# A change to a kernel

A Trainium2 kernel in Tile for eight cores. Each change is traced through the code before it is run; then its result is given, and at the end why.

## The inputs

From the reference program:

~~~python
D_MODEL = 1024
BATCH = 1
SEQ = 512
DEPTH = 2
HEAD_DIM = 64
ROPE_THETA = 10000.0
LN_EPS = 1e-5
A_HEADS = 8
MOBA_BLOCK = 256
MOBA_TOPK = 3
MOBA_Q_CHUNK = 32
B_HEADS = 8
B_KV_HEADS = 2
SWA_WINDOW = 128
C_HEADS = 8
C_NOPE_DIM = 64
C_ROPE_DIM = 32
C_V_DIM = 64
C_KV_LATENT = 128
IDX_HEADS = 8
IDX_DIM = 32
DSA_TOPK = 256
DSA_Q_CHUNK = 128
D_HEADS = 8
SB_Q_BLOCK = 128
MIX_WIDTH = A_HEADS * HEAD_DIM + B_HEADS * HEAD_DIM
EVEN_SIZES = (A_HEADS * HEAD_DIM, A_HEADS * HEAD_DIM, A_HEADS * HEAD_DIM,
              B_HEADS * HEAD_DIM, B_KV_HEADS * HEAD_DIM, B_KV_HEADS * HEAD_DIM, MIX_WIDTH)
ODD_SIZES = (C_HEADS * C_NOPE_DIM, C_HEADS * C_ROPE_DIM, C_KV_LATENT, C_ROPE_DIM,
             IDX_HEADS * IDX_DIM, IDX_DIM, IDX_HEADS,
             D_HEADS * HEAD_DIM, D_HEADS * HEAD_DIM, D_HEADS * HEAD_DIM, MIX_WIDTH)
EVEN_IN = sum(EVEN_SIZES)
ODD_IN = sum(ODD_SIZES)
DEEPNORM_ALPHA = (2 * DEPTH) ** 0.25
DEEPNORM_BETA = (8 * DEPTH) ** -0.25
def setup_float32(seed: int = 0) -> dict:
    key = jax.random.key(0)
    ks = jax.random.split(key, 13)
    n_even = (DEPTH + 1) // 2
    n_odd = DEPTH // 2
    def nrm(k, shape, s):
        return jax.random.normal(k, shape, jnp.float32) * s
    return {
        'x': nrm(ks[0], (BATCH, SEQ, D_MODEL), 1.0),
        'c': nrm(ks[1], (BATCH, D_MODEL), 1.0),
        'w_ada': nrm(ks[2], (DEPTH, D_MODEL, 3 * D_MODEL), 0.1 * D_MODEL ** -0.5),
        'b_ada': nrm(ks[3], (DEPTH, 3 * D_MODEL), 0.01),
        'w_in_even': nrm(ks[4], (n_even, D_MODEL, EVEN_IN), D_MODEL ** -0.5),
        'sink_logits': nrm(ks[5], (n_even, B_HEADS), 1.0),
        'w_in_odd': nrm(ks[6], (n_odd, D_MODEL, ODD_IN), D_MODEL ** -0.5),
        'kv_norm_g': 1.0 + nrm(ks[7], (n_odd, C_KV_LATENT), 0.02),
        'w_uk': nrm(ks[8], (n_odd, C_HEADS, C_KV_LATENT, C_NOPE_DIM), C_KV_LATENT ** -0.5),
        'w_uv': nrm(ks[9], (n_odd, C_HEADS, C_KV_LATENT, C_V_DIM), C_KV_LATENT ** -0.5),
        'w_out': nrm(ks[10], (DEPTH, MIX_WIDTH, D_MODEL), MIX_WIDTH ** -0.5 * DEEPNORM_BETA),
        'ln_g': 1.0 + nrm(ks[11], (DEPTH, D_MODEL), 0.02),
        'ln_b': nrm(ks[12], (DEPTH, D_MODEL), 0.02),
    }
def setup_float32(seed=0):
    import zlib
    import numpy as np
    out = dict(_drawn_inputs(seed))
    spreads = {}
    factors = {'b_ada': 8.0, 'sink_logits': 8.0, 'kv_norm_g': 8.0, 'w_uk': 2.813}
    for name, (base, spread) in spreads.items():
        noise = np.random.default_rng([zlib.crc32(name.encode()), seed]).standard_normal(out[name].shape)
        drawn = base * np.exp(spread * noise) if base else spread * noise
        out[name] = __import__('jax').numpy.asarray(drawn.astype(out[name].dtype))
    for name, factor in factors.items():
        out[name] = (out[name] * factor).astype(out[name].dtype)
    return out
def setup_inputs():
    return {k: jnp.asarray(v).astype(jnp.bfloat16) for k, v in setup_float32(0).items()}
~~~

## The kernel

This version passes the check below. Parts that the changes do not touch are left out, as marked.

~~~python
import ml_dtypes
import numpy as np
import concourse.bass as bass
from concourse import mybir
ACT = mybir.ActivationFunctionType
ALU = mybir.AluOpType
AX = mybir.AxisListType
BF = mybir.dt.bfloat16
FH = mybir.dt.float16
F32 = mybir.dt.float32
CORES = ("core_a", "core_b", "hbm")
ALPHA = 4.0 ** 0.25
EPS = 1e-5
BIG = 1e9
def input_shard_spec():
    return {
        "w_ada": (None, None, CORES),
        "b_ada": (None, CORES),
        "sink_logits": (None, CORES),
    }
def _tables():
    t = {}
# ... lines 23 to 44 left out
    sb = np.where(q >= k, -BIG, 0.0)
# ... lines 46 to 67 left out
    cols.append(np.tile(np.arange(1, 9), (128, 1)))
# ... lines 69 to 72 left out
def kernel(tc, ins, outs):
    nc = tc.nc
    RG = [list(range(8))]
    tb = {n: nc.inline_tensor(np.ascontiguousarray(a), name="tb_" + n) for n, a in _tables().items()}
    pid = nc.sync.partition_id()
    V, S, T, P = nc.vector, nc.scalar, nc.tensor, nc.gpsimd
    SYNC = mybir.DependencyInfo(mybir.DependencyClass.Sync, mybir.DependencyReason.DATA)
    with (
        tc.sbuf_pool(name="k", bufs=1) as kp,
        tc.sbuf_pool(name="w", bufs=2) as wp,
        tc.psum_pool(name="pm", bufs=4) as pm,
        tc.psum_pool(name="pt", bufs=2) as pt,
        tc.psum_pool(name="po", bufs=1) as po,
        tc.psum_pool(name="pd", bufs=1) as pd,
    ):
        S.preload_act_table_set("natural_log_exp_and_others")
        gates = []
        def dma(out, in_):
            d = nc.sync.dma_start(out=out, in_=in_)
            for g in gates:
                tc.add_manual_dep(d.ins, g.ins.name, SYNC, reason="order of the loads")
            return d
        def gate_loads(*insts):
            gates[:] = list(insts)
        def sb(shape, dt, name, tag=None):
            return kp.tile(shape, dt, name=name, tag=tag or name)
# ... lines 99 to 107 left out
        cc = cc_cm.__enter__()
        def bcast(out, in_, sem, **kw):
            inc = cc.remote_dma_broadcast_einops(out, in_, remote_sem=cc.sems[sem], **kw)
            cc.wait_inc(cc.sems[sem], inc, acquire=[out])
        rows0 = sb([16, 128], BF, "rows0")
        dma(out=rows0[0:8, :], in_=ins["c"][0].rearrange("(k p) -> k p", p=128))
        dma(out=rows0[8:14, :], in_=ins["b_ada"].rearrange("l (j p) -> (l j) p", p=128))
        identt = sb([128, 128], BF, "ident")
        dma(out=identt[:], in_=tb["ident"][:])
# ... lines 117 to 124 left out
        for hf in range(2):
            dma(out=xs[:, :, 512 * hf:512 * hf + 512], in_=xv[:, :, 512 * hf:512 * hf + 512])
        ones = sb([128, 512], BF, "ones")
        V.memset(ones[:], 1.0)
        mones = sb([128, 128], BF, "mones")
        P.memset(mones[:], -1.0)
        eps = sb([128, 1], F32, "eps")
        V.memset(eps[:], EPS)
        def warm(rhs, n):
            dmy = pd.tile([128, 512], F32, name="dmy", tag="dmy")
            for _ in range(n):
                T.matmul(dmy[:, 0:rhs.shape[1]], lhsT=ones[0:rhs.shape[0], 0:128], rhs=rhs, start=True, stop=True)
        def silu_parts(cl, w, nm, p1=128):
            e = wp.tile([128, w], F32, name="e" + nm, tag="e%d" % w)
            S.activation(e[0:p1, :], cl, ACT.Exp, scale=-1.0)
            S.activation(e[0:p1, :], e[0:p1, :], ACT.Ln, bias=1.0)
            s = wp.tile([128, w], FH, name="s" + nm, tag="s%d" % w)
            S.activation(s[0:p1, :], e[0:p1, :], ACT.Exp, scale=-1.0)
            return s
        E = mybir.EngineType
        man = tc.manual_schedule(engines={E.PE, E.DVE, E.Activation, E.Pool})
        man.__enter__()
        warm(ones[:], 6)
        pr0 = pt.tile([128, 16], BF, name="pr0", tag="t")
        T.transpose(pr0[:, 0:14], rows0[0:14, :], ident[0:14, 0:14])
# ... lines 150 to 156 left out
        def ada_send(l, recv, sem):
            ps = pt.tile([128, 4], F32, name="pada", tag="t")
            for j in range(3):
                for k in range(8):
                    T.matmul(ps[:, j:j + 1], lhsT=wada[l][:, k, 128 * j:128 * j + 128], rhs=cond[:, k:k + 1], start=(k == 0), stop=(k == 7))
            pay = sb([128, 3], F32, "adapay%d" % l)
            last = V.tensor_tensor(pay[:], ps[:, 0:3], r0[:, 8 + 3 * l:11 + 3 * l], ALU.add)
            bcast(recv[:], pay[:], sem, repeat="R p f -> S p R f")
            return last
        def ada_mod(l, recv):
            mod = recv[:].rearrange("p a b -> p (a b)")
            sc1 = sb([128, 8], F32, "sc1_%d" % l)
            V.tensor_scalar(sc1[:], mod[:, 8:16], 1.0, None, ALU.add)
            g1 = sb([128, 8], F32, "g1_%d" % l)
            V.tensor_scalar(g1[:], mod[:, 16:24], 1.0, None, ALU.add)
            return mod[:, 0:8], sc1, g1
        warm(ones[:], 5)
        sent0 = ada_send(0, recv0, 0)
        gate_loads(sent0)
# ... lines 176 to 181 left out
        dma(out=wq[:, :, 0:64], in_=we[:, :, bass.ds(pid * 64, 64)])
        dma(out=wq[:, :, 64:128], in_=we[:, :, bass.ds(pid * 64 + 1536, 64)])
        dma(out=wk[:, :, 0:64], in_=we[:, :, bass.ds(pid * 64 + 512, 64)])
        dma(out=wk[:, :, 64:128], in_=we[:, :, bass.ds(kvg * 64 + 2048, 64)])
        c0 = sb([128, 384], BF, "c0")
        dma(out=c0[:], in_=tb["c0"][:])
        rope64 = sb([128, 1024], FH, "rope64")
        dma(out=rope64[:], in_=tb["rope64"][:])
        snk = sb([1, 1], BF, "snk")
        dma(out=snk[:], in_=ins["sink_logits"][:, :])
        dma(out=wg[:, :, 0:64], in_=we[:, :, bass.ds(pid * 64 + 2304, 64)])
        dma(out=wg[:, :, 64:128], in_=we[:, :, bass.ds(pid * 64 + 2816, 64)])
        dma(out=wv[:, :, 0:64], in_=we[:, :, bass.ds(pid * 64 + 1024, 64)])
        dma(out=wv[:, :, 64:128], in_=we[:, :, bass.ds(kvg * 64 + 2176, 64)])
# ... lines 196 to 199 left out
        dma(out=rows1[0:8, :], in_=ins["ln_g"][0].rearrange("(k p) -> k p", p=128))
        dma(out=rows1[8:16, :], in_=ins["ln_b"][0].rearrange("(k p) -> k p", p=128))
        dma(out=rows1[16:17, :], in_=ins["kv_norm_g"][:, :])
        dma(out=wada[1], in_=wav[1])
        wi = ins["w_in_odd"][0].rearrange("(k p) d -> p k d", p=128)
        OQN, OQR, OCKV, OCKR, OIQ, OIK, OIW, ODQ, ODK, ODV, OG = np.cumsum([0, 512, 256, 128, 32, 256, 32, 8, 512, 512, 512]).tolist()
        c1 = sb([128, 678], BF, "c1")
        dma(out=c1[:], in_=tb["c1"][:])
        w_ik1 = sb([128, 8, 32], BF, "w_ik1")
        dma(out=w_ik1[:], in_=wi[:, :, OIK:OIK + 32])
        own32 = sb([128, 128], F32, "own32")
        dma(out=own32[:], in_=tb["own32"][bass.ds(pid * 128, 128), :])
        wo0 = sb([128, 8, 1024], BF, "wo0", "wo0")
        for hf in range(2):
            dma(out=wo0[64 * hf:64 * hf + 64, :, :], in_=ins["w_out"][0][512 * hf:512 * hf + 512, :].rearrange("(r p) f -> p r f", p=64))
        swap64 = c0[:, 0:128]
        caus = c0[:, 128:256]
        prevm = c0[:, 256:384]
        swap32 = c1[:, 0:128]
        sbm = c1[:, 128:256]
        negtri = c1[:, 256:384]
        sel = c1[:, 384:512]
# ... lines 222 to 224 left out
        blk4 = c1[:, 674:678]
        identh = sb([128, 128], FH, "identh")
        P.tensor_copy(identh[:], ident)
        lnones = sb([128, 128], FH, "lnones")
        P.memset(lnones[:], 1.0 / 1024)
# ... lines 230 to 236 left out
        pxs = []
        warm(ones[:], 4)
        for kk in range(4):
            px = pm.tile([128, 2, 512], BF, name="px", tag="mm")
# ... lines 241 to 245 left out
            if kk == 1:
                warm(ones[:], 3)
        warm(xs[:, 3, 512:1024], 2)
        sh0, sc0, g0 = ada_mod(0, recv0)
        hT = sb([128, 8, 512], FH, "hT")
        for k in range(8):
            px, u = pxs[k // 2], k % 2
            if k in (1, 4, 6):
                S.activation(hT[:, k, :], px[:, u, :], ACT.Identity, bias=sh0[:, k:k + 1], scale=sc0[:, k:k + 1])
            else:
                V.tensor_scalar(hT[:, k, :], px[:, u, :], sc0[:, k:k + 1], sh0[:, k:k + 1], ALU.mult, ALU.add)
        def proj(w, M, rhs_of, name):
            ps = pm.tile([128, 512], F32, name=name, tag="mm")
            for k in range(8):
                T.matmul(ps[0:M, :], lhsT=w[:, k, 0:M], rhs=rhs_of(k), start=(k == 0), stop=(k == 7))
            return ps
        def rope(out, ps, swap, cos, sin, nm):
            raw = wp.tile([128, 512], FH, name="raw" + nm)
            S.copy(raw[:], ps[:])
            sw = pt.tile([128, 512], F32, name="sw" + nm, tag="t")
            T.matmul(sw[:], lhsT=swap, rhs=raw[:], start=True, stop=True)
            t1 = wp.tile([128, 512], FH, name="t1" + nm)
            V.tensor_tensor(t1[:], raw[:], cos, ALU.mult)
            t2 = wp.tile([128, 512], FH, name="t2" + nm)
            V.tensor_tensor(t2[:], sw[:], sin, ALU.mult)
            V.tensor_tensor(out, t1[:], t2[:], ALU.add)
        def gate_silu(ps, nm, p1=128):
            cl = wp.tile([128, 512], FH, name="cl" + nm, tag="clg")
            V.tensor_scalar(cl[0:p1, :], ps[0:p1, :], -40.0, None, ALU.max)
            s = silu_parts(cl[0:p1, :], 512, nm, p1)
            g = sb([128, 512], FH, "gate" + nm)
            V.tensor_tensor(g[0:p1, :], cl[0:p1, :], s[0:p1, :], ALU.mult)
            return g
# ... lines 279 to 282 left out
        def rope_a(ps):
            raw = wp.tile([128, 512], FH, name="rawa")
            S.copy(raw[:], ps[:])
            return raw
        def rope_b(raw):
            sw = pt.tile([128, 512], F32, name="swa", tag="t")
            T.matmul(sw[:], lhsT=swap64, rhs=raw[:], start=True, stop=True)
            return sw
        ropet = sb([128, 4, 512], FH, "ropet", "zc")
        def rope_c(o, raw, sw, i):
            V.tensor_tensor(ropet[:, i, :], raw[:], cos, ALU.mult)
            V.tensor_tensor(ropet[:, i + 1, :], sw[:], sin, ALU.mult)
            V.tensor_tensor(o, ropet[:, i, :], ropet[:, i + 1, :], ALU.add)
# ... lines 296 to 299 left out
        pk = pm.tile([128, 512], F32, name="pk", tag="mm")
# ... lines 301 to 308 left out
        pg = pd.tile([128, 512], F32, name="pg", tag="dmy")
# ... lines 310 to 314 left out
        clg = wp.tile([128, 512], FH, name="cl0", tag="clg")
        V.tensor_scalar(clg[:], pg[:], -40.0, None, ALU.max)
        eg0 = wp.tile([128, 512], F32, name="eg0", tag="e512")
        S.activation(eg0[:], clg[:], ACT.Exp, scale=-1.0)
        psv = pd.tile([128, 4, 128], F32, name="psv", tag="dmy")
        def psv_mm(t):
            for k in range(8):
                T.matmul(psv[:, t, :], lhsT=hT[:, k, 128 * t:128 * t + 128], rhs=wv[:, k, :], start=(k == 0), stop=(k == 7))
        def gated(oT, src, gate, t, p0, p1):
            return V.tensor_tensor(
                oT[p0:p1, 4 * (t % 2):4 * (t % 2) + 4, t // 2, :],
                src.rearrange("p (s b) -> p s b", b=32),
                gate[p0:p1, 128 * t:128 * t + 128].rearrange("p (s b) -> p s b", b=32),
                ALU.mult,
            )
        A = [dict() for _ in range(4)]
        sm_ = sb([128, 8], F32, "sm_")
        def f_S(t):
            d = A[t]
            q0 = 128 * t
            nA = q0 + 128
            k0 = max(0, q0 - 128)
            nB = nA - k0
            d.update(nA=nA, nB=nB, k0=k0)
            sA = d["sA"] = po.tile([128, 512], F32, name="sA1", tag="o") if t == 1 else pm.tile([128, 512], F32, name="sA", tag="mm")
            T.matmul(sA[:, 0:nA], lhsT=qT[0:64, q0:q0 + 128], rhs=kT[0:64, 0:nA], start=True, stop=False)
            T.matmul(sA[:, q0:nA], lhsT=ident, rhs=caus, start=False, stop=True)
            sB = d["sB"] = pt.tile([128, 512], F32, name="sB1", tag="t") if t == 1 else pm.tile([128, 512], F32, name="sB", tag="mm")
            T.matmul(sB[:, nB:nB + 1], lhsT=ones[0:1, 0:128], rhs=snk8[:], start=True, stop=True)
            T.matmul(sB[:, 0:nB], lhsT=qT[64:128, q0:q0 + 128], rhs=kT[64:128, k0:nA], start=True, stop=False)
            if t > 0:
                T.matmul(sB[:, 0:128], lhsT=ident, rhs=prevm, start=False, stop=False)
            T.matmul(sB[:, nB - 128:nB], lhsT=ident, rhs=caus, start=False, stop=True)
        def f_MX(t):
            d = A[t]
            mx = sb([128, 2], F32, "mx%d" % t)
            nb = d["nb"] = sb([128, 2], F32, "nb%d" % t)
            V.tensor_reduce(mx[:, 0:1], d["sA"][:, 0:d["nA"]], AX.X, ALU.max)
            V.tensor_reduce(mx[:, 1:2], d["sB"][:, 0:d["nB"] + 1], AX.X, ALU.max)
            V.tensor_scalar(nb[:], mx[:], -0.125, None, ALU.mult)
        def f_EX(t):
            d = A[t]
            nA, nB, nb = d["nA"], d["nB"], d["nb"]
            pe = d["pe"] = sb([128, nA + nB + 2], FH, "pe%d" % t)
            sm = sm_[:, 2 * t:2 * t + 2]
            S.activation(pe[:, 0:nA], d["sA"][:, 0:nA], ACT.Exp, bias=nb[:, 0:1], scale=0.125, accum_out=sm[:, 0:1])
            S.activation(pe[:, nA:nA + nB + 1], d["sB"][:, 0:nB + 1], ACT.Exp, bias=nb[:, 1:2], scale=0.125, accum_out=sm[:, 1:2])
        def f_TP(t):
            d = A[t]
            pT = d["pT"] = pt.tile([128, 6, 128], FH, name="pT", tag="t")
            for j in range((d["nA"] + d["nB"]) // 128):
                T.transpose(pT[:, j, :], d["pe"][:, 128 * j:128 * j + 128], identh[:])
        def f_EV(t, act=False):
            d = A[t]
            ja, jb = d["nA"] // 128, (d["nA"] + d["nB"]) // 128
            pTs = d["pTs"] = sb([128, jb, 128], FH, "pTs%d" % t)
            (S.copy if act else V.tensor_copy)(pTs[:], d["pT"][:, 0:jb, :])
            d.update(ja=ja, jb=jb)
        def f_PV(t):
            d = A[t]
            ja, jb = d["ja"], d["jb"]
            oo = d["oo"] = pm.tile([128, 2, 64], F32, name="oo", tag="mm")
            for j in range(ja, jb):
                T.matmul(oo[:, 1, :], lhsT=d["pTs"][:, j, :], rhs=vv[:, d["k0"] // 128 + j - ja, 64:128], start=(j == ja), stop=(j == jb - 1))
            for j in range(ja):
                T.matmul(oo[:, 0, :], lhsT=d["pTs"][:, j, :], rhs=vv[:, j, 0:64], start=(j == 0), stop=(j == ja - 1))
        def f_RN(t):
            d = A[t]
            on = d["on"] = sb([128, 2, 64], FH, "on%d" % t)
            V.tensor_tensor(on[:], d["oo"][:], rc[:, 2 * t:2 * t + 2].unsqueeze(2).to_broadcast([128, 2, 64]), ALU.mult)
        def f_TO(t):
            T.transpose(ot[:, t, :], A[t]["on"][:].rearrange("p a b -> p (a b)"), identh[:])
        def f_GT(t):
            return gated(oT0, ot[:, t, :], gate0, t, 0, 128)
        f_S(3)
        psv_mm(0)
        f_S(2)
        psv_mm(1)
        f_S(1)
        f_MX(3)
        f_EX(3)
        f_MX(2)
        f_EX(2)
        f_MX(1)
        f_EX(1)
        f_TP(3)
        f_EV(3)
        psv_mm(2)
        f_S(0)
        f_MX(0)
        f_EX(0)
        f_TP(2)
        f_EV(2)
        psv_mm(3)
        S.copy(vv[:], psv[:])
        f_TP(1)
        f_EV(1)
        f_PV(3)
        f_TP(0)
        f_EV(0)
        rc = sb([128, 8], F32, "rc")
        V.reciprocal(rc[:], sm_[:])
        f_PV(2)
        f_PV(1)
        f_PV(0)
        S.activation(eg0[:], eg0[:], ACT.Ln, bias=1.0)
        sg0 = wp.tile([128, 512], FH, name="sg0", tag="s512")
        S.activation(sg0[:], eg0[:], ACT.Exp, scale=-1.0)
        ot = po.tile([128, 4, 128], FH, name="ot", tag="o")
        for t in (3, 2, 1, 0):
            f_RN(t)
            f_TO(t)
# ... lines 427 to 432 left out
        self_ = sb([64, 128], F32, "self")
        P.tensor_copy(self_[:], sel[0:64, :])
        w_ik = sb([128, 8, 4, 32], BF, "w_ik")
        P.tensor_copy(w_ik[:], w_ik1[:].unsqueeze(2).to_broadcast([128, 8, 4, 32]))
        bcast(oR0[:], oT0[:].rearrange("p s a b -> p s (a b)"), 1, rearrange="R p S f -> S p R f")
        gate_loads(lastg)
        w_iq1 = sb([128, 8, 256], BF, "w_iq1")
        dma(out=w_iq1[:], in_=wi[:, :, OIQ:OIQ + 256])
        w_iw = sb([128, 8, 8], BF, "w_iw")
        dma(out=w_iw[:], in_=wi[:, :, OIW:OIW + 8])
        w_ckr1 = sb([128, 8, 32], BF, "w_ckr1")
        dma(out=w_ckr1[:], in_=wi[:, :, OCKR:OCKR + 32])
        w_ckv = sb([128, 8, 128], BF, "w_ckv")
        dma(out=w_ckv[:], in_=wi[:, :, OCKV:OCKV + 128])
        cm = sb([128, 512], BF, "cm")
        dma(out=cm[:], in_=tb["cm"][bass.ds(pid * 128, 128), :])
        ks = sb([128, 15], F32, "ks")
        dma(out=ks[:], in_=tb["ks"][:])
        w_cqn = sb([128, 8, 512], BF, "w_cqn", "wada")
        dma(out=w_cqn[:], in_=wi[:, :, OQN:OQN + 512])
        w_cqr = sb([128, 8, 256], BF, "w_cqr")
        dma(out=w_cqr[:], in_=wi[:, :, OQR:OQR + 256])
        pr1 = pt.tile([128, 32], BF, name="pr1", tag="t")
        T.transpose(pr1[:, 0:17], rows1[0:17, :], ident[0:17, 0:17])
        r1 = sb([128, 17], F32, "r1")
        V.tensor_copy(r1[:], pr1[:, 0:17])
        pxo = pt.tile([128, 8, 64], BF, name="pxo", tag="t")
# ... lines 460 to 465 left out
        w_iq = sb([128, 8, 4, 2, 64], BF, "w_iq")
        w_iqv = w_iq1[:].rearrange("p k (u c) -> p k u c", u=4)
        for d in range(2):
            P.tensor_copy(w_iq[:, :, :, d, :], w_iqv)
        gbc = sb([128, 8, 64], FH, "gbc")
        mod1g = recv0b[:].rearrange("p a b -> p (a b)")[:, 16:24]
        P.tensor_copy(gbc[:], mod1g.unsqueeze(2).to_broadcast([128, 8, 64]))
        zz = sb([128, 8, 2, 64], FH, "zz")
        z32 = sb([128, 8, 64], F32, "z32")
        ypss = []
        for k in range(8):
            if k % 2 == 0:
                yps = pm.tile([128, 2, 64], F32, name="yps", tag="mm")
# ... lines 479 to 481 left out
        st = pt.tile([128, 2, 64], F32, name="st", tag="t")
        for i in range(4):
            c = slice(2 * i, 2 * i + 2)
            for k in range(2 * i, 2 * i + 2):
                V.scalar_tensor_tensor(z32[:, k, :], ypss[i][:, k % 2, :], g0[:, k:k + 1], ax0[:, k, :], ALU.mult, ALU.add)
            (V.tensor_copy if i == 3 else S.copy)(zz[:, c, 0, :], z32[:, c, :])
            S.activation(zz[:, c, 1, :], z32[:, c, :], ACT.Square, scale=1.0 / 16)
            for k in range(2 * i, 2 * i + 2):
                T.matmul(st[:].rearrange("p a b -> p (a b)"), lhsT=lnones[:], rhs=zz[:, k, :, :].rearrange("p a b -> p (a b)"), start=(k == 0), stop=(k == 7))
        warm(wo0[:, 0, 0:512], 14)
        def rstd_of(out, var):
            S.activation(out, var, ACT.Ln, bias=eps[:])
            S.activation(out, out, ACT.Exp, scale=-0.5)
        sh1, sc1, g1 = ada_mod(1, recv0b)
# ... lines 496 to 528 left out
        def hr_send(hf):
            bcast(hR[hf][:], hL[:, 4 * hf:4 * hf + 4, :].rearrange("p k (a b) -> p k a b", a=2), 3 + 5 * hf, repeat="R p k a b -> S p k a R b")
# ... lines 531 to 535 left out
        p1 = pm.tile([128, 64], F32, name="p1", tag="mm")
        p2 = pm.tile([128, 4, 64], F32, name="p2", tag="mm")
        def proj_half(out, lhs_of, hl):
            for k in range(8):
                T.matmul(out, lhsT=lhs_of(k), rhs=hs[hl][:, k, :], start=(hl == 0 and k == 0), stop=(hl == 1 and k == 7))
        def ro_a(ps, n, nm, dt=F32):
            raw = sb([128, n, 64], dt, "raw" + nm)
            S.copy(raw[:], ps)
            return raw
        def ro_b(raw, n, nm, dt=F32):
            sw = pt.tile([128, n, 64], F32, name="sw" + nm, tag="t")
            T.matmul(sw[:].rearrange("p a b -> p (a b)"), lhsT=(swap32f[:] if dt == F32 else swap32), rhs=raw[:].rearrange("p a b -> p (a b)"), start=True, stop=True)
            return sw
        def ro_c1(raw, n, nm, dt=F32):
            t1 = sb([128, n, 64], dt, "t1" + nm)
            V.tensor_tensor(t1[:], raw[:], own32[:, 0:64].unsqueeze(1).to_broadcast([128, n, 64]), ALU.mult)
            return t1
        def ro_c2(t1, sw, n, nm, dt=F32, out=None):
            t2 = sb([128, n, 64], dt, "t2" + nm)
            V.tensor_tensor(t2[:], sw[:], own32[:, 64:128].unsqueeze(1).to_broadcast([128, n, 64]), ALU.mult)
            V.tensor_tensor(t1[:] if out is None else out, t1[:], t2[:], ALU.add)
        def w_iq_of(u):
            return lambda k: w_iq[:, k, u, :, :].rearrange("p d c -> p (d c)")
# ... lines 559 to 582 left out
        piq = pt.tile([64, 8], F32, name="piq", tag="t")
# ... lines 584 to 589 left out
        p1b = pm.tile([128, 2, 64], F32, name="p1b", tag="mm")
        for k in range(8):
            T.matmul(p1b[:, 0, :], lhsT=w_ckv[:, k, :], rhs=hL[:, k, :], start=(k == 0), stop=(k == 7))
        piw = pt.tile([128, 8], F32, name="piw", tag="t")
# ... lines 594 to 596 left out
        pcq = pd.tile([128, 6, 64], F32, name="pcq", tag="dmy")
        def cq_r(u):
            for k in range(8):
                T.matmul(pcq[:, 4 + u, :], lhsT=w_cqr[:, k, 128 * u:128 * u + 128], rhs=hL[:, k, :], start=(k == 0), stop=(k == 7))
        def cq_n(u):
            for k in range(8):
                T.matmul(pcq[:, u, :], lhsT=w_cqn[:, k, 128 * u:128 * u + 128], rhs=hL[:, k, :], start=(k == 0), stop=(k == 7))
        cq_r(0)
        cq_r(1)
        psc = po.tile([128, 512], F32, name="psc", tag="o")
# ... lines 607 to 610 left out
        def iq_add(c):
            n = c.stop - c.start
            V.tensor_tensor(t2q[:, c], sq1[:, c], own32[:, 64:128].unsqueeze(1).to_broadcast([128, n, 64]), ALU.mult)
            V.tensor_tensor(tq1[:, c], tq1[:, c], t2q[:, c], ALU.add)
            V.tensor_copy(iqh[64:128, c], tq1[64:128, c])
            for j in range(2):
                S.copy(bd[32 * j:32 * j + 32, c, j, :], tq1[32 * j:32 * j + 32, c])
        def iq_low(c):
            for j in range(2):
                r_ = slice(64 + 32 * j, 96 + 32 * j)
                V.tensor_tensor(bd[r_, c, j, :], tq1[r_, c], iqh[r_, c], ALU.subtract)
# ... lines 622 to 644 left out
        def flat(ap):
            return ap.rearrange("p a r b -> p (a r b)")
# ... lines 647 to 650 left out
        h1 = [flat(hR[k // 4][:, k % 4]) for k in range(8)]
        rls = []
        rlt = sb([128, 8, 512], FH, "rlt", "hT")
        def sc_qk(u):
            pr = pm.tile([128, 512], F32, name="prel", tag="mm")
            T.matmul(pr[:], lhsT=bd[:, u].rearrange("p h q -> p (h q)"), rhs=ikT, start=True, stop=False)
            T.matmul(pr[:], lhsT=bd[0:64, u].rearrange("p h q -> p (h q)"), rhs=ikT2[0:64, :], start=False, stop=True)
            rl, rl2 = rlt[:, u, :], rlt[:, 4 + u, :]
            S.activation(rl, pr[:], ACT.Relu)
            V.scalar_tensor_tensor(rl2, pr[:], 0.0, rl, ALU.max, ALU.subtract)
            rls.append((rl, rl2))
        def sc_hi(u):
            T.matmul(psc[:], lhsT=ssel[:, 0, u, :], rhs=rls[u][0], start=(u == 0), stop=False)
        def sc_lo(u):
            T.matmul(psc[:], lhsT=ssel[:, 1, u, :], rhs=rls[u][0], start=False, stop=False)
        def sc_l2(u):
            T.matmul(psc[:], lhsT=ssel[:, 0, u, :], rhs=rls[u][1], start=False, stop=(u == 3))
        for u in range(4):
            sc_qk(u)
        pms = pt.tile([128, 64], F32, name="pms", tag="t")
# ... lines 671 to 696 left out
        dma(out=wuk[:], in_=ins["w_uk"][0].rearrange("h c d -> c h d"))
        w_d = sb([128, 8, 128], BF, "w_d", "wq")
        dma(out=w_d[:, :, 0:64], in_=wi[:, :, bass.ds(pid * 64 + ODQ, 64)])
        dma(out=w_d[:, :, 64:128], in_=wi[:, :, bass.ds(pid * 64 + ODK, 64)])
        w_gdv = sb([128, 8, 128], BF, "w_gdv", "wk")
        dma(out=w_gdv[:, :, 0:64], in_=wi[:, :, bass.ds(pid * 64 + OG + 512, 64)])
        dma(out=w_gdv[:, :, 64:128], in_=wi[:, :, bass.ds(pid * 64 + ODV, 64)])
# ... lines 704 to 710 left out
        def late_loads():
            dma(out=w_gc[:], in_=wi[:, :, OG:OG + 512])
            dma(out=wuv[:], in_=ins["w_uv"][0].rearrange("h c d -> c h d"))
            for hf in (1, 0):
                dma(out=wo1[:, 4 * hf:4 * hf + 4, :], in_=w1v[:, 4 * hf:4 * hf + 4, :])
            for hf in range(2):
                dma(out=lng1[64 * hf:64 * hf + 64, :], in_=ins["ln_g"][1:2, 512 * hf:512 * hf + 512].partition_broadcast(64))
                dma(out=lnb1[64 * hf:64 * hf + 64, :], in_=ins["ln_b"][1:2, 512 * hf:512 * hf + 512].partition_broadcast(64))
        late_loads()
        G = {}
        def pe_pd(k0):
            def f():
                if k0 == 0:
                    G["pd"] = pm.tile([128, 512], F32, name="pd", tag="mm")
                for k in range(k0, k0 + 4):
                    T.matmul(G["pd"][:], lhsT=w_d[:, k, :], rhs=h1[k], start=(k == 0), stop=(k == 7))
            return f
        def po_pd():
            dq = G["dq"] = sb([64, 512], FH, "dq")
            dk = G["dk"] = sb([64, 512], FH, "dk")
            S.activation(dq[:], G["pd"][0:64, :], ACT.Copy, scale=0.125)
            S.copy(dk[:], G["pd"][64:128, :])
        def pe_pg(k0, k1):
            def f():
                if k0 == 0:
                    G["pg"] = pm.tile([128, 512], F32, name="pgd", tag="mm")
                for k in range(k0, k1):
                    T.matmul(G["pg"][:], lhsT=w_gdv[:, k, :], rhs=h1[k], start=(k == 0), stop=(k == 7))
            return f
        def po_gs():
            G["dvT"] = sb([128, 512], FH, "dvT")
            S.copy(G["dvT"][:], G["pg"][:])
        def po_pg():
            gS = G["dvT"]
            cl = G["cl"] = wp.tile([128, 512], FH, name="cl1", tag="clg")
            V.tensor_scalar(cl[0:64, :], gS[0:64, :], -40.0, None, ALU.max)
        def pe_dv():
            pdv = G["pdv"] = pt.tile([128, 4, 64], FH, name="pdv", tag="t")
            for t in range(4):
                T.transpose(pdv[:, t, :], G["dvT"][64:128, 128 * t:128 * t + 128], identh[64:128, 64:128])
        def po_dv():
            dv = G["dv"] = sb([128, 4, 64], FH, "dv")
            S.copy(dv[:], G["pdv"][:])
        def po_g_parts():
            e = G["eg"] = wp.tile([128, 512], F32, name="eg1", tag="e512")
            sg = G["sg"] = wp.tile([128, 512], FH, name="sg1", tag="s512")
            cl = G["cl"][0:64, :]
            S.activation(e[0:64, :], cl, ACT.Exp, scale=-1.0)
            yield
            S.activation(e[0:64, :], e[0:64, :], ACT.Ln, bias=1.0)
            yield
            S.activation(sg[0:64, :], e[0:64, :], ACT.Exp, scale=-1.0)
            yield
        def po_gate():
            s_ = G["sg"]
            gD = G["gD"] = sb([64, 512], FH, "gD")
            P.tensor_tensor(gD[:], G["cl"][0:64, :], s_[0:64, :], ALU.mult)
# ... lines 768 to 770 left out
        def pe_z(i):
            def f():
                q0 = 128 * i
                n = 512 - q0
                pz = G["pz%d" % i] = pm.tile([128, 512], F32, name="pz", tag="mm")
                T.matmul(pz[:, 0:n], lhsT=G["dk"][:, q0:q0 + 128], rhs=G["dq"][:, q0:512], start=True, stop=False)
                T.matmul(pz[:, 0:128], lhsT=ident, rhs=sbm, start=False, stop=True)
            return f
        def po_zc(i):
            q0 = 128 * i
            n = 512 - q0
            V.tensor_scalar(zc[:, i, q0:512], G["pz%d" % i][:, 0:n], 40.0, -3000.0, ALU.min, ALU.max)
        def po_ez(i):
            q0 = 128 * i
            n = 512 - q0
            ez = wp.tile([128, 512], F32, name="ez", tag="ez")
            S.activation(ez[:, 0:n], zc[:, i, q0:512], ACT.Exp)
            return ez
        def po_ln(i, ez):
            q0 = 128 * i
            S.activation(sp[:, i, q0:512], ez[:, 0:512 - q0], ACT.Ln, bias=1.0)
        def po_sp(i):
            q0 = 128 * i
            n = 512 - q0
            ez = wp.tile([128, 512], F32, name="ez", tag="e512")
            S.activation(ez[:, 0:n], zc[:, i, q0:512], ACT.Exp)
            S.activation(sp[:, i, q0:512], ez[:, 0:n], ACT.Ln, bias=1.0)
        def pe_a(i):
            q0 = 128 * i
            n = 512 - q0
            if i == 3 or i == 0:
                G["pa%d" % i] = po.tile([128, 512], F32, name="pa", tag="o")
            elif i == 1:
                G["pa1"] = pd.tile([128, 512], F32, name="pa1", tag="dmy")
            pa = G["pa3"][:, 128:384] if i == 2 else G["pa%d" % i][:, 0:n]
            T.matmul(pa, lhsT=ident, rhs=zc[:, i, q0:512], start=True, stop=False)
            T.matmul(pa, lhsT=negtri, rhs=sp[:, i, q0:512], start=False, stop=(i == 3))
            for i2 in range(i + 1, 4):
                T.matmul(pa[:, 128 * i2 - q0:n], lhsT=mones[:], rhs=sp[:, i2, 128 * i2:512], start=False, stop=(i2 == 3))
        def po_a(i):
            n = {2: 384, 1: 384, 0: 512}[i]
            o = {2: 0, 1: 384, 0: 768}[i]
            S.activation(aT[:, o:o + n], G["pa%d" % (3 if i == 2 else i)][:, 0:n], ACT.Exp)
        def pe_pv():
            pod = G["pod"] = pd.tile([64, 512], F32, name="pod", tag="dmy")
            for i in range(4):
                q0 = 128 * i
                a0 = (768, 384, 128, 0)[i]
                T.matmul(pod[:, q0:512], lhsT=G["dv"][:, i, :], rhs=aT[:, a0:a0 + 512 - q0], start=(i == 0), stop=(i == 3), skip_group_check=True)
        def po_pv():
            oT1 = sb([64, 8, 2, 32], FH, "oT1")
            V.tensor_tensor(oT1[:].rearrange("p s a b -> p a s b"), G["pod"][:].rearrange("p (a s b) -> p a s b", a=2, s=8), G["gD"][:].rearrange("p (a s b) -> p a s b", a=2, s=8), ALU.mult)
            bcast(oR1[:], oT1[:].rearrange("p s a b -> p s (a b)"), 6, rearrange="R p S f -> S p R f")
        def pe_puk():
            pukT = G["pukT"] = pt.tile([128, 4, 128], BF, name="pukT", tag="t")
            for u in range(4):
                T.transpose(pukT[:, u, :], wuk[:, 2 * u:2 * u + 2, :].rearrange("p h d -> p (h d)"), ident)
        def po_puk():
            wukT = G["wukT"] = sb([128, 4, 128], BF, "wukT")
            S.copy(wukT[:], G["pukT"][:])
        G["qn"], G["rc"] = qn, rqc0
        def pe_ql():
            G["pql"] = []
            for e in range(2):
                pql = pm.tile([128, 4, 64], F32, name="pql", tag="mm")
                G["pql"].append(pql)
                for u in range(4):
                    T.matmul(pql[:, u, :], lhsT=G["wukT"][64 * e:64 * e + 64, u, :], rhs=G["qn"][64 * e:64 * e + 64, u, :], start=True, stop=True)
        def po_ql1():
            G["tc"] = sb([128, 2, 64], FH, "t1c")
            P.tensor_tensor(G["tc"][:], G["rc"][:], own32[:, 0:64].unsqueeze(1).to_broadcast([128, 2, 64]), ALU.mult)
            ql = G["ql"] = sb([128, 2, 8, 32], FH, "ql")
            for e in range(2):
                S.copy(ql[:].rearrange("p a (u e) b -> p a u e b", e=2)[:, :, :, e], G["pql"][e][:].rearrange("p u (a b) -> p a u b", a=2))
        def po_ql2():
            t2 = sb([128, 2, 64], FH, "t2c")
            V.tensor_tensor(t2[:], G["sc"][:], own32[:, 64:128].unsqueeze(1).to_broadcast([128, 2, 64]), ALU.mult)
            rc = sb([128, 2, 64], FH, "rqc")
            P.tensor_tensor(rc[:], G["tc"][:], t2[:], ALU.add)
            bdr = G["bdr"] = sb([128, 2, 2, 4, 32], FH, "bdr")
            for ht in range(2):
                P.tensor_tensor(
                    bdr[:, ht],
                    rc[:, ht, :].rearrange("p (a b) -> p a b", a=2).unsqueeze(2).to_broadcast([128, 2, 4, 32]),
                    blk4.unsqueeze(1).unsqueeze(3).to_broadcast([128, 2, 4, 32]),
                    ALU.mult,
                )
        def pe_kt():
            pkt = G["pkt"] = pt.tile([128, 4, 128], FH, name="pkt", tag="t")
            for j in range(4):
                T.transpose(pkt[:, j, :], ckvT[:, 128 * j:128 * j + 128], identh[:])
        def po_kt():
            ckt = G["ckt"] = sb([128, 4, 128], FH, "ckt")
            S.copy(ckt[:], G["pkt"][:])
        def pe_g(a, b):
            if a == 0:
                G["pgc"] = pd.tile([128, 256], F32, name="pgc", tag="dmy")
            for u in range(a, b):
                for k in range(8):
                    T.matmul(G["pgc"][:, 64 * u:64 * u + 64], lhsT=w_gc[:, k, 128 * u:128 * u + 128], rhs=hL[:, k, :], start=(k == 0), stop=(k == 7))
        def po_g1():
            G["clc"] = sb([128, 256], FH, "clgc")
            V.tensor_scalar(G["clc"][:], G["pgc"][:], -40.0, None, ALU.max)
        def po_g2():
            sgc = silu_parts(G["clc"][:], 256, "gc")
            gC = G["gC"] = sb([128, 4, 64], FH, "gC")
            P.tensor_tensor(gC[:].rearrange("p a b -> p (a b)"), G["clc"][:], sgc[:], ALU.mult)
        def pe_x():
            G["pxr"] = pm.tile([128, 512], F32, name="pxr", tag="mm")
            G["pgr"] = pm.tile([128, 512], F32, name="pgr", tag="mm")
            for k in range(8):
                hf = 64 * (k // 4)
                cs = slice(128 * (k % 4), 128 * (k % 4) + 128)
                T.matmul(G["pxr"][hf:hf + 64, cs], lhsT=x1[:, k, :], rhs=ident, start=True, stop=True)
            for k in range(8):
                hf = 64 * (k // 4)
                cs = slice(128 * (k % 4), 128 * (k % 4) + 128)
                T.matmul(G["pgr"][hf:hf + 64, cs], lhsT=gbc[:, k, :], rhs=ident, start=True, stop=True)
        csc = 96.0 ** -0.5
        tiles = []
        def pe_s(a, ht):
            def f():
                n = 256 * (a + 1)
                ps = pm.tile([128, 512], F32, name="sC", tag="mm")[:, 0:n]
                T.matmul(ps, lhsT=G["ql"][:, a, 4 * ht:4 * ht + 4, :].rearrange("p h b -> p (h b)"), rhs=ckvT[:, 0:n], start=True, stop=False, skip_group_check=True)
                T.matmul(ps, lhsT=G["bdr"][:, ht, a].rearrange("p h b -> p (h b)"), rhs=ckrT[:, 0:n], start=False, stop=False, skip_group_check=True)
                tiles.append(dict(a=a, ht=ht, n=n, ps=ps))
            return f
        mn = sb([128, 1], F32, "mn")
# ... lines 900 to 902 left out
        pe_puk()
        G["sc"] = ro_b(G["rc"], 2, "c", FH)
        pe_pd(0)()
        pe_pd(4)()
# ... lines 907 to 914 left out
        V.tensor_scalar(rng[:, 0:1], mxs[:], mn[:], 1e-30, ALU.subtract, ALU.max)
        V.reciprocal(rng[:, 1:2], rng[:, 0:1])
        inv = rng[:, 1:2]
        u16 = sb([128, 512], FH, "u16")
# ... lines 919 to 926 left out
        V.tensor_scalar(thr[:], ks[:, 0:2], lo[:, 0:1], None, ALU.add)
        S.activation(u32[:], u32[:], ACT.Identity, scale=inv)
        P.tensor_tensor(u32[:], u32[:], cm[:], ALU.add)
        dl = sb([128, 1], F32, "dl")
        S.activation(dl[:], lo[:, 0:1], ACT.Abs)
        S.activation(dl[:], dl[:], ACT.Identity, bias=1.0)
        def r0():
            pe_pg(5, 8)()
            pe_z(0)()
            pe_z(1)()
        def r1():
            pe_z(2)()
            pe_z(3)()
            pe_kt()
        def r2():
            pe_dv()
            pe_g(0, 4)
        def r3():
            pe_s(1, 0)()
            pe_s(0, 0)()
        def r4():
            pe_s(1, 1)()
            pe_s(0, 1)()
        def d0():
            po_ql2()
            po_gs()
        def d1():
            po_zc(0)
            po_sp(0)
            po_kt()
        def d2():
            po_pg()
            gp = po_g_parts()
            next(gp)
            po_zc(1)
            e1 = po_ez(1)
            next(gp)
            po_ln(1, e1)
            next(gp)
            po_dv()
        def d3():
            po_zc(2)
            po_zc(3)
            e2, e3 = po_ez(2), po_ez(3)
            po_ln(2, e2)
            po_ln(3, e3)
            po_gate()
        def d4():
            po_g1()
        pns = po.tile([128, 8], F32, name="pns", tag="o")
        pes, dvs = (r0, r1, r2, r3, r4), (d0, d1, d2, d3, d4)
        for i in range(5):
# ... lines 979 to 1004 left out
            dvs[i]()
            V.scalar_tensor_tensor(thr[:, 0:w_], pn.to_broadcast([128, w_]), step, pre[:, 0:w_], ALU.mult, ALU.add)
            V.scalar_tensor_tensor(lo[:, i + 1:i + 2], pn, step, lo[:, i:i + 1], ALU.mult, ALU.add)
        nhi = sb([128, 1], F32, "nhi")
        V.tensor_scalar(nhi[:], thr[:, 0:1], -1.0, None, ALU.mult)
        cs_ = sb([128, 1], F32, "cs")
        junk2 = sb([128, 512], FH, "junk2")
        S.activation(junk2[:], u32[:], ACT.Sign, bias=nhi[:], accum_out=cs_[:])
        w32 = sb([128, 512], F32, "w32")
        V.scalar_tensor_tensor(w32[:], u32[:], thr[:, 0:1], u32[:], ALU.is_lt, ALU.add)
        m8 = sb([128, 8], F32, "m8")
        V.max(out=m8[:], in_=w32[:])
        pe_a(3)
        pe_a(2)
        po_a(2)
        pe_a(1)
        po_a(1)
        pe_a(0)
        po_g2()
        po_a(0)
        rk = sb([128, 1], F32, "rk")
        V.tensor_scalar(rk[:], cs_[:], -0.5, -128.0, ALU.mult, ALU.add)
        j8 = sb([128, 8], F32, "j8")
        tv = sb([128, 1], F32, "tv")
        V.scalar_tensor_tensor(j8[:], ks[:, 7:15], rk[:], m8[:], ALU.is_equal, ALU.mult, accum_out=tv[:])
        lo1 = sb([128, 1], F32, "lo1")
# ... lines 1031 to 1035 left out
        def g_mask(d):
            a = d["a"]
            T.matmul(d["ps"], lhsT=negsel[32 * a:32 * a + 32, :], rhs=uns[32 * a:32 * a + 32, 0:d["n"]], start=False, stop=True, skip_group_check=True)
        def g_max(d):
            mx = wp.tile([128, 1], F32, name="mxC")
            V.tensor_reduce(mx[:], d["ps"], AX.X, ALU.max)
            d["nb"] = wp.tile([128, 1], F32, name="nbC")
            V.tensor_scalar(d["nb"][:], mx[:], -csc, None, ALU.mult)
        def g_exp(d):
            i = 2 * d["a"] + d["ht"]
            d["pe"] = sb([128, 512], FH, "peC%d" % i)
            d["sm"] = sb([128, 1], F32, "smC%d" % i)
            S.activation(d["pe"][:, 0:d["n"]], d["ps"], ACT.Exp, bias=d["nb"][:], scale=csc, accum_out=d["sm"][:])
        def g_norm(d):
            rc = wp.tile([128, 1], F32, name="rcC")
            V.reciprocal(rc[:], d["sm"][:])
            V.tensor_scalar(d["pe"][:, 0:d["n"]], d["pe"][:, 0:d["n"]], rc[:], None, ALU.mult)
        def g_tp(d):
            d["pT"] = pt.tile([128, 4, 128], FH, name="pTC", tag="t")
            for j in range(d["n"] // 128):
                T.transpose(d["pT"][:, j, :], d["pe"][:, 128 * j:128 * j + 128], identh[:])
        def g_ev(d, eng):
            nb_ = d["n"] // 128
            d["pTs"] = wp.tile([128, 4, 128], FH, name="pTsC")
            (S.copy if eng is S else V.tensor_copy)(d["pTs"][:, 0:nb_, :], d["pT"][:, 0:nb_, :])
        def g_pv(d):
            nb_ = d["n"] // 128
            out = pol[:, d["a"], 4 * d["ht"]:4 * d["ht"] + 4, :].rearrange("p h b -> p (h b)")
            for j in range(nb_):
                T.matmul(out, lhsT=ckt[:, j, :], rhs=d["pTs"][:, j, :], start=(j == 0), stop=(j == nb_ - 1))
        t0, t1, t2, t3 = tiles
        pols = []
        def g_pol():
            pols.append(pm.tile([128, 2, 4, 32], F32, name="pol", tag="mm"))
        def g_pv(d):
            nb_ = d["n"] // 128
            out = pols[d["ht"]][:, d["a"]].rearrange("p h b -> p (h b)")
            for j in range(nb_):
                T.matmul(out, lhsT=ckt[:, j, :], rhs=d["pTs"][:, j, :], start=(j == 0), stop=(j == nb_ - 1))
        ol = sb([128, 8, 2, 32], FH, "ol")
        oC = sb([128, 4, 64], FH, "oC")
        puv = po.tile([128, 4, 64], F32, name="puv", tag="o")
        def g_ol(ht):
            V.tensor_copy(ol[:, 4 * ht:4 * ht + 4].rearrange("p h a b -> p a h b"), pols[ht][:])
        def g_uv(ht):
            for h in range(4 * ht, 4 * ht + 4):
                p0 = 64 * (h % 2)
                T.matmul(puv[p0:p0 + 64, h // 2, :], lhsT=wuv[:, h, :], rhs=ol[:, h].rearrange("p a b -> p (a b)"), start=True, stop=True)
        def g_oc(ht):
            c = slice(2 * ht, 2 * ht + 2)
            V.tensor_tensor(oC[:, c], puv[:, c], G["gC"][:, c], ALU.mult)
        def g_py(us, lhs, first=False, last=False):
            for hf in range(2):
                for u in us:
                    T.matmul(py[64 * hf:64 * hf + 64, :], lhsT=lhs[:, u % 4, :], rhs=wo1[:, u, 512 * hf:512 * hf + 512], start=(first and u == us[0]), stop=(last and u == us[-1]), skip_group_check=True)
        for d in tiles:
            g_mask(d)
        oR1p = sb([128, 4, 64], FH, "oR1p")
        oR1v = oR1[:].rearrange("p (u e) f -> p u e f", e=2)
        pe_pv()
        g_max(t0)
        g_exp(t0)
        g_max(t1)
        g_exp(t1)
        po_pv()
        g_max(t2)
        g_exp(t2)
        g_norm(t0)
        g_tp(t0)
        g_max(t3)
        g_exp(t3)
        g_norm(t1)
        pe_x()
        g_tp(t1)
        g_ev(t0, V)
        g_ev(t1, S)
        g_pol()
        g_pv(t0)
        g_norm(t2)
        g_tp(t2)
        g_pv(t1)
        g_norm(t3)
        g_tp(t3)
        g_ev(t2, V)
        g_ev(t3, S)
        g_ol(0)
        gr = sb([128, 512], F32, "gr")
        S.activation(gr[:], G["pgr"][:], ACT.Identity, bias=1.0)
        S.copy(oR1p[0:64], oR1v[:, :, 0, :])
        S.copy(oR1p[64:128], oR1v[:, :, 1, :])
        g_pol()
        g_pv(t2)
        g_pv(t3)
        g_uv(0)
        g_ol(1)
        g_oc(0)
        py = pd.tile([128, 512], F32, name="py", tag="dmy")
        g_py((4, 5, 6, 7), oR1p, first=True)
        g_uv(1)
        g_oc(1)
        g_py((0, 1), oC)
        g_py((2, 3), oC, last=True)
        z1 = sb([128, 512], F32, "z1", "h32")
        s2 = sb([128, 2], F32, "s2")
        sq1_ = sb([128, 512], F32, "sq1", "zz")
        V.tensor_tensor(z1[:], py[:], gr[:], ALU.mult)
        V.scalar_tensor_tensor(z1[:], G["pxr"][:], ALPHA, z1[:], ALU.mult, ALU.add, accum_out=s2[:, 0:1])
        S.activation(sq1_[:], z1[:], ACT.Square, accum_out=s2[:, 1:2])
        pst = pt.tile([128, 2], F32, name="pst", tag="t")
        T.matmul(pst[:], lhsT=pairm[:], rhs=s2[:], start=True, stop=True)
        ms = sb([128, 2], F32, "ms")
        V.tensor_scalar(ms[:], pst[:], 1.0 / 1024, None, ALU.mult)
        v1 = sb([128, 1], F32, "v1")
        V.scalar_tensor_tensor(v1[:], ms[:, 0:1], ms[:, 0:1], ms[:, 1:2], ALU.mult, ALU.subtract)
        S.activation(v1[:], v1[:], ACT.Ln, bias=eps[:], scale=-1.0)
        S.activation(v1[:], v1[:], ACT.Exp, scale=-0.5)
        V.scalar_tensor_tensor(z1[:], z1[:], ms[:, 0:1], lng1[:], ALU.subtract, ALU.mult)
# ... lines 1153 to 1166 left out
~~~

## The check

Each version is built for the chip and then run in the instruction-level simulator with its race detector on. The run must end, and the outputs must be finite and agree with the reference within bounds. A version can fail by a data race, a semaphore race, a deadlock, NaN or inf, wrong values, a read of memory that it has not written, or a refusal by the build. The simulator fills memory that was never written with NaN and refuses most reads of bytes that still belong to an earlier tile. Tile gives a tile its slot at its first write; tiles of one tag take their slots in the order in which the code first writes them, while other ready work may be reordered; a deadlock over slots is found when the kernel is built. The race detector takes semaphore waits and drains, with what follows from them, as order. Queue order serves between TensorE's matmuls and transposes, except in the row-tile case below; on another engine it does not order a compute instruction's write after an earlier compute instruction's read, whatever the distance. It also counts as data races, when nothing orders them, two engines on one PSUM bank and 32-partition quadrant, reads included; two matmuls from different row tiles of one tiling mode into one bank and quadrant; and two Pool instructions in which different Q7 cores both read or both write the same 16 partitions, the cores being counted from each operand's start partition. A wait on an engine's compute instruction covers its earlier compute instructions. Most reads of SBUF or PSUM bytes last written under another tensor's name are refused, padding included.

## Change 1, to the kernel above

~~~diff
--- before.py
+++ after.py
@@ -134,6 +134,9 @@
             dmy = pd.tile([128, 512], F32, name="dmy", tag="dmy")
             for _ in range(n):
                 T.matmul(dmy[:, 0:rhs.shape[1]], lhsT=ones[0:rhs.shape[0], 0:128], rhs=rhs, start=True, stop=True)
+        def fill(bank, rhs, n):
+            for _ in range(n):
+                T.matmul(bank[:, 0:rhs.shape[1]], lhsT=ones[:, 0:128], rhs=rhs, start=True, stop=True)
         def silu_parts(cl, w, nm, p1=128):
             e = wp.tile([128, w], F32, name="e" + nm, tag="e%d" % w)
             S.activation(e[0:p1, :], cl, ACT.Exp, scale=-1.0)
@@ -212,6 +215,8 @@
         wo0 = sb([128, 8, 1024], BF, "wo0", "wo0")
         for hf in range(2):
             dma(out=wo0[64 * hf:64 * hf + 64, :, :], in_=ins["w_out"][0][512 * hf:512 * hf + 512, :].rearrange("(r p) f -> p r f", p=64))
+        w_iq1 = sb([128, 8, 256], BF, "w_iq1")
+        dma(out=w_iq1[:], in_=wi[:, :, OIQ:OIQ + 256])
         swap64 = c0[:, 0:128]
         caus = c0[:, 128:256]
         prevm = c0[:, 256:384]
@@ -387,37 +392,37 @@
         def f_GT(t):
             return gated(oT0, ot[:, t, :], gate0, t, 0, 128)
         f_S(3)
+        f_S(2)
+        f_S(1)
         psv_mm(0)
-        f_S(2)
-        psv_mm(1)
-        f_S(1)
+        f_S(0)
         f_MX(3)
         f_EX(3)
         f_MX(2)
         f_EX(2)
         f_MX(1)
         f_EX(1)
+        f_MX(0)
+        f_EX(0)
         f_TP(3)
         f_EV(3)
+        psv_mm(1)
         psv_mm(2)
-        f_S(0)
-        f_MX(0)
-        f_EX(0)
         f_TP(2)
         f_EV(2)
         psv_mm(3)
+        S.activation(eg0[:], eg0[:], ACT.Ln, bias=1.0)
         S.copy(vv[:], psv[:])
         f_TP(1)
         f_EV(1)
-        f_PV(3)
         f_TP(0)
         f_EV(0)
+        f_PV(3)
         rc = sb([128, 8], F32, "rc")
         V.reciprocal(rc[:], sm_[:])
         f_PV(2)
         f_PV(1)
         f_PV(0)
-        S.activation(eg0[:], eg0[:], ACT.Ln, bias=1.0)
         sg0 = wp.tile([128, 512], FH, name="sg0", tag="s512")
         S.activation(sg0[:], eg0[:], ACT.Exp, scale=-1.0)
         ot = po.tile([128, 4, 128], FH, name="ot", tag="o")
@@ -436,8 +441,6 @@
         P.tensor_copy(w_ik[:], w_ik1[:].unsqueeze(2).to_broadcast([128, 8, 4, 32]))
         bcast(oR0[:], oT0[:].rearrange("p s a b -> p s (a b)"), 1, rearrange="R p S f -> S p R f")
         gate_loads(lastg)
-        w_iq1 = sb([128, 8, 256], BF, "w_iq1")
-        dma(out=w_iq1[:], in_=wi[:, :, OIQ:OIQ + 256])
         w_iw = sb([128, 8, 8], BF, "w_iw")
         dma(out=w_iw[:], in_=wi[:, :, OIW:OIW + 8])
         w_ckr1 = sb([128, 8, 32], BF, "w_ckr1")
@@ -935,18 +938,23 @@
             pe_z(0)()
             pe_z(1)()
         def r1():
+            G["fb"] = pt.tile([128, 512], F32, name="fb", tag="t")
             pe_z(2)()
             pe_z(3)()
             pe_kt()
+            fill(G["fb"], h1[0], 2)
         def r2():
             pe_dv()
             pe_g(0, 4)
+            G["fb"] = pt.tile([128, 512], F32, name="fb", tag="t")
         def r3():
             pe_s(1, 0)()
             pe_s(0, 0)()
+            fill(G["fb"], h1[0], 3)
         def r4():
             pe_s(1, 1)()
             pe_s(0, 1)()
+            fill(G["fb"], h1[0], 1)
         def d0():
             po_ql2()
             po_gs()
@@ -1019,9 +1027,6 @@
         po_a(2)
         pe_a(1)
         po_a(1)
-        pe_a(0)
-        po_g2()
-        po_a(0)
         rk = sb([128, 1], F32, "rk")
         V.tensor_scalar(rk[:], cs_[:], -0.5, -128.0, ALU.mult, ALU.add)
         j8 = sb([128, 8], F32, "j8")
@@ -1047,13 +1052,14 @@
             d["sm"] = sb([128, 1], F32, "smC%d" % i)
             S.activation(d["pe"][:, 0:d["n"]], d["ps"], ACT.Exp, bias=d["nb"][:], scale=csc, accum_out=d["sm"][:])
         def g_norm(d):
+            d["dg"] = sb([128, 128], FH, "dgC%d" % (2 * d["a"] + d["ht"]), "dgC%d" % d["a"])
             rc = wp.tile([128, 1], F32, name="rcC")
             V.reciprocal(rc[:], d["sm"][:])
-            V.tensor_scalar(d["pe"][:, 0:d["n"]], d["pe"][:, 0:d["n"]], rc[:], None, ALU.mult)
+            V.tensor_scalar(d["dg"][:], identh[:], rc[:], None, ALU.mult)
         def g_tp(d):
-            d["pT"] = pt.tile([128, 4, 128], FH, name="pTC", tag="t")
+            d["pT"] = pt.tile([128, 4, 128], F32, name="pTC", tag="t")
             for j in range(d["n"] // 128):
-                T.transpose(d["pT"][:, j, :], d["pe"][:, 128 * j:128 * j + 128], identh[:])
+                T.matmul(d["pT"][:, j, :], lhsT=d["pe"][:, 128 * j:128 * j + 128], rhs=d["dg"][:], start=True, stop=True)
         def g_ev(d, eng):
             nb_ = d["n"] // 128
             d["pTs"] = wp.tile([128, 4, 128], FH, name="pTsC")
@@ -1074,7 +1080,6 @@
                 T.matmul(out, lhsT=ckt[:, j, :], rhs=d["pTs"][:, j, :], start=(j == 0), stop=(j == nb_ - 1))
         ol = sb([128, 8, 2, 32], FH, "ol")
         oC = sb([128, 4, 64], FH, "oC")
-        puv = po.tile([128, 4, 64], F32, name="puv", tag="o")
         def g_ol(ht):
             V.tensor_copy(ol[:, 4 * ht:4 * ht + 4].rearrange("p h a b -> p a h b"), pols[ht][:])
         def g_uv(ht):
@@ -1092,48 +1097,55 @@
             g_mask(d)
         oR1p = sb([128, 4, 64], FH, "oR1p")
         oR1v = oR1[:].rearrange("p (u e) f -> p u e f", e=2)
-        pe_pv()
+        pe_a(0)
+        fill(G["fb"], h1[0], 2)
         g_max(t0)
         g_exp(t0)
         g_max(t1)
         g_exp(t1)
-        po_pv()
+        po_a(0)
         g_max(t2)
         g_exp(t2)
         g_norm(t0)
-        g_tp(t0)
         g_max(t3)
         g_exp(t3)
         g_norm(t1)
-        pe_x()
+        g_tp(t0)
+        pe_pv()
+        g_ev(t0, V)
         g_tp(t1)
-        g_ev(t0, V)
+        pu = po.tile([128, 512], F32, name="puv", tag="o")
+        puv = pu[:, 0:256].rearrange("p (u f) -> p u f", u=4)
+        fill(pu, h1[0], 1)
+        g_norm(t2)
         g_ev(t1, S)
+        po_pv()
         g_pol()
         g_pv(t0)
-        g_norm(t2)
         g_tp(t2)
         g_pv(t1)
         g_norm(t3)
+        g_ev(t2, V)
         g_tp(t3)
-        g_ev(t2, V)
+        po_g2()
+        g_ol(0)
         g_ev(t3, S)
-        g_ol(0)
-        gr = sb([128, 512], F32, "gr")
-        S.activation(gr[:], G["pgr"][:], ACT.Identity, bias=1.0)
-        S.copy(oR1p[0:64], oR1v[:, :, 0, :])
-        S.copy(oR1p[64:128], oR1v[:, :, 1, :])
+        pe_x()
+        g_uv(0)
         g_pol()
         g_pv(t2)
         g_pv(t3)
-        g_uv(0)
+        gr = sb([128, 512], F32, "gr")
+        S.activation(gr[:], G["pgr"][:], ACT.Identity, bias=1.0)
+        g_oc(0)
         g_ol(1)
-        g_oc(0)
+        S.copy(oR1p[0:64], oR1v[:, :, 0, :])
+        P.tensor_copy(oR1p[64:128], oR1v[:, :, 1, :])
         py = pd.tile([128, 512], F32, name="py", tag="dmy")
-        g_py((4, 5, 6, 7), oR1p, first=True)
+        g_py((0, 1), oC, first=True)
         g_uv(1)
         g_oc(1)
-        g_py((0, 1), oC)
+        g_py((4, 5, 6, 7), oR1p)
         g_py((2, 3), oC, last=True)
         z1 = sb([128, 512], F32, "z1", "h32")
         s2 = sb([128, 2], F32, "s2")
~~~

### Trace

1. Hunks in order.
 - `fill(bank, rhs, n)`: a new helper whose matmuls have lhsT `ones[:, 0:128]`.
 - `w_iq1` tile and load move up, before `gate_loads(lastg)`.
 - Attention A is reordered: `f_S`, `psv_mm`, `f_MX`/`f_EX`(0), the `Ln` on `eg0`, `f_PV(3)`. Tags mm, t, o, dmy.
 - `r1` to `r4` gain two `fb` tiles of tag "t" and fills from `h1[0]`.
 - `pe_a(0)`, `po_g2`, `po_a(0)` leave their place after `po_a(1)`.
 - `g_norm` writes a diagonal `dg` (tags dgC0, dgC1), and `g_tp` becomes matmuls into F32.
 - `puv` becomes a view of a 512-column `pu`, first filled.
 - The tail is reordered: `po_g2` late, `pe_x` later, the `oR1p[64:128]` copy moves from ACT to Pool, and `g_py` starts with (0, 1).

2. `fill` operands. `ones` is BF, and `h1[0]` is already a moving operand against the BF `w_d` in `pe_pd`. Output is [128, 512] F32, 2048 bytes, one bank. `fb` is never read, which is also how `dmy` is used. Legal.

3. `w_iq1`. It has its own tag in a bufs=1 pool, so its bytes are unchanged, and its reader `P.tensor_copy(w_iq[:, :, :, d, :], w_iqv)` stays later. The load carries the `sent0` gate instead of `lastg`. No wait is lost that guarded its bytes.

4. Does `f_S(0)` starve on "mm" (4 slots)? `f_S(3)` and `f_S(2)` take four; `f_S(1)` uses "o" and "t". `f_S(0)` writes two more while `f_EX(3)` stands later in the code. The release of sA3/sB3 needs DVE `f_MX(3)`, then ACT `f_EX(3)`. Both need only `f_S(3)`, already ahead on PE. PE waits, DVE and ACT advance, and there is no cycle. `f_MX(0)`/`f_EX(0)` then need `f_S(0)`, which is also ahead of `f_TP(3)`.

5. `psv`, tag "dmy": it needs `pg` read, and `V.tensor_scalar(clg[:], pg[:], ...)` precedes it. `psv_mm` 0..3 all come before `S.copy(vv[:], psv[:])`, and `f_PV(3)` comes after it. The `Ln` on `eg0` still follows its `Exp` and precedes `sg0`. Each `pTs` is evacuated before its `f_PV`. Sound.

6. `fb` on tag "t" (2 slots). In `r1`, first writes are `pkt`, then fb1. The older holders are `pukT`, and `G["sc"]`, which is read in `d0` by `po_ql2`. `pdv` in `r2` follows `po_kt` (`d1`) and fb1's last fill. fb2 is first written in `r3`, not at its tile() call in `r2`; the other slot is pdv's, read in `d2`. fb2's last write is the fill after `pe_a(0)`; only then do `pT` t0 and t1 need both slots. Lines 979 to 1004 and 1031 to 1035 are left out; no guess about them. What is printed leaves no cycle.

7. Moved `pe_a(0)`. Tag "o": pa3's last reader is `po_a(2)`, earlier on ACT. PE order: masks, `pe_a(0)`, fill, `g_tp(t0)`, `pe_pv`. ACT order: exp t0, exp t1, `po_a(0)`, exp t2, exp t3. `pe_pv` reads `aT` after `po_a(0)`; `pod` in "dmy" needs `po_a(1)`. `pu` takes "o" after `po_a(0)`. No loop closes.

8. `dg`. t0 is a=1, t1 a=0, t2 a=1, t3 a=0, so the tags run dgC1, dgC0, dgC1, dgC0. `g_norm(t2)` waits for `g_tp(t0)`, which PE issues first; `g_norm(t3)` waits for `g_tp(t1)`. Matmul of `pe` block j with `dg`: out[k, q] = pe[q, k]·rc[q], the normalised transpose. Row sums are at least about 1, so rc in fp16 is safe. `pT` is 4·128·4 = 2048 bytes, one bank. Each matmul has `start=True`; a clear drops bits and keeps data, as the Trainium skill's PSUM page says, and nothing accumulates. `pTsC` (2 bufs): `g_ev(t2)` needs `g_pv(t0)`, and PE has that before `g_tp(t2)`.

9. `pu`: the fill writes 512 columns, then `g_uv` overwrites with `start=True`; columns 0:256 over both partition halves are written before `g_oc` reads its half. The fill and `g_uv` both contract over 128 rows, so no row tiles are mixed.

10. `g_py`: the first call starts at u = 0 in each half, (4, 5, 6, 7) adds, and u = 3 stops. `oC` 0, 1 come from `g_oc(0)` before it; 2, 3 from `g_oc(1)`. `py` takes "dmy" after `po_pv`. In "mm": pol0, pxr, pgr, pol1 follow the four sC tiles, all read by their exps. Values agree.

11. `po_g2` late: `clc` comes from `d4`. Its last instruction, `P.tensor_tensor(gC[:]..., G["clc"][:], sgc[:], ALU.mult)`, is on Pool over 128 partitions. `g_oc(0)` reads `gC` later on DVE. The data are fine.

12. `P.tensor_copy(oR1p[64:128], oR1v[:, :, 1, :])`. The old `S.copy` into `oR1p[0:64]` from the same `oR1v` shows 64 input partitions, starting at 0. With cores counted from each operand's start, core 0 reads 0-15 and writes 64-79, core 1 writes 80-95, up to core 3 writing 112-127. Every other printed Pool operand starts at partition 0 (`self_`, `gD`, `gC`, `bdr`, `w_iq`), so in those of 128 partitions core 4 writes 64-79.

13. Is there a Pool neighbour unordered with this copy? The last printed Pool compute instruction before it is the `gC` multiply, where cores 4 to 7 write 64-127. The Trainium skill's GPSIMD page says consecutive Pool instructions are not a barrier: a core starts the next one as soon as its own share is done. So cores 0 to 3 can leave `gC` early and write 64-127 of `oR1p` while cores 4 to 7 still write 64-127 of `gC`. The check counts different cores writing the same 16 partitions as a race, with "both read" included, so shared bytes are not asked for.

14. Does some wait close it? The copy needs `oR1`, whose arrival comes from the `po_pv` broadcast; that hangs on `oT1`, that is `pod` and `gD`. None of these depends on `gC`, whose input `sgc` is made after `po_pv` in the code. `oR1p` has its own name, is first written here, and replaces no printed reader. `gC`'s only reader is `g_oc` on DVE, and the copy does not wait for it. Different tiles give Tile no data dependency between the two. Before the change the copy was on ACT and the pair did not exist.

15. Weighing. Slots, banks, values and first writes hold in the printed code. The one likely fault found is the shifted Pool copy against the `gC` multiply, with no ordering wait found in the printed code. Remaining doubt: whether the detector applies the core rule to different tiles, and what order the left-out receive mechanism adds. Forecast: a data race at the `oR1p[64:128]` copy.

Verdict before the run: it fails with a data race (chance of passing: 36 in 100).

### Result

The version passed the check.

## Why change 1 passed

A near version was refused by the build:

~~~text
AssertionError: tensor_tensor on nc.gpsimd: divide with in0 dt.float16, in1 dt.float32 and out dt.float16 has no Pool-engine datapath: with a floating-point out the Pool engine runs only pow, or add, subtract and mult on floating-point inputs (neuron-cc: NCC_IBIR766 "the Pool engine only supports pow/add/subtract/mult for float TensorTensor", or NCC_IXCG966 / NCC_IXCG083 when in0 is a 32- or 64-bit integer); use nc.vector.tensor_tensor
~~~

From that version to this one:

~~~diff
--- before.py
+++ after.py
@@ -1053,6 +1053,8 @@
             S.activation(d["pe"][:, 0:d["n"]], d["ps"], ACT.Exp, bias=d["nb"][:], scale=csc, accum_out=d["sm"][:])
         def g_norm(d):
-            d["dg"] = sb([128, 128], FH, "dgC%d" % (2 * d["a"] + d["ht"]))
-            P.tensor_tensor(d["dg"][:], identh[:], d["sm"][:].to_broadcast([128, 128]), ALU.divide)
+            d["dg"] = sb([128, 128], FH, "dgC%d" % (2 * d["a"] + d["ht"]), "dgC%d" % d["a"])
+            rc = wp.tile([128, 1], F32, name="rcC")
+            V.reciprocal(rc[:], d["sm"][:])
+            V.tensor_scalar(d["dg"][:], identh[:], rc[:], None, ALU.mult)
         def g_tp(d):
             d["pT"] = pt.tile([128, 4, 128], F32, name="pTC", tag="t")
~~~

Softmax normalisation moved from `pe` into `dg`, and the version passes the build because `dg` is not built by a divide on Pool.

The near version used `P.tensor_tensor(..., identh[:], d["sm"][:].to_broadcast([128, 128]), ALU.divide)`. The message refuses it: with a floating-point output, Pool runs only pow, or add, subtract and mult on floating-point inputs. That rule comes from the message.

Here `V.reciprocal(rc[:], d["sm"][:])` and `V.tensor_scalar(d["dg"][:], identh[:], rc[:], None, ALU.mult)` do the work on the Vector engine. The Pool arithmetic that change 1 moves with `po_g2()`, `P.tensor_tensor(gC[:]...)`, is a mult, so it is allowed; the Pool instruction that it adds, the copy into `oR1p[64:128]`, does no arithmetic.

The values hold: the matmul with `dg` gives the transpose times rc per column. Masking precedes `g_max`, so each sum lies between about 1 and 512, safe for rc in fp16. The near version also gave every `dg` its own tag; here t0 and t2 share dgC1, t1 and t3 dgC0. Each `g_tp` stands before the `g_norm` that reuses its slot.

The Pool copy into `oR1p[64:128]` and the `gC` multiply touch no common bytes: different tiles, each under its own tag. By the check's rule that alone is not why no race was reported, so something likely orders the pair; no message names it.

The trace in hindsight. Step 14 most likely went wrong in finding no wait between the two, and step 15 made of it a forecast that the run refuted. Step 13 read the core rule as covering Pool instructions on different tiles, without shared bytes. The wording of the check allows that reading, but it counts such a pair only when nothing orders it. The printed lines show no shared bytes: `gC` and `oR1p` are separate tiles, `clc` and `sgc` are not read by the copy, and `oR1v` is not touched by the multiply. The core arithmetic of step 12 was right. The stale read that the GPSIMD page describes needs one instruction to read what another core wrote in the one before, which does not happen here.

Step 14 found no printed wait between the two; by the check's rule some order is needed, though no run shows what protects the pair.

Step 8 checked slots and values of `dg`, but did not ask whether its operation is legal on its engine, the place where the near version failed. Steps 4 to 7, 9 and 10 hold on recount.

To carry over. When a Pool operand is moved to another start partition, check whether in any two Pool instructions different cores both read or both write the same 16 partitions, whatever the tiles, and whether anything orders them, before calling a race. When arithmetic is placed on Pool, check that the operation is one it runs for floating-point output.
